# A change to a kernel

A Trainium2 kernel in Tile for eight cores. Each change is traced through the code before it is run; then its result is given, and at the end why.

## The inputs

From the reference program:

~~~python
D_MODEL = 1024
BATCH = 1
SEQ = 1024
DEPTH = 2
GRID_W = 64
CTX_LEN = 256
HEAD_DIM = 64
N_Q_HEADS = 16
N_KV_HEADS = 4
Q_PER_KV = N_Q_HEADS // N_KV_HEADS
D_ATTN = N_Q_HEADS * HEAD_DIM
D_KV = N_KV_HEADS * HEAD_DIM
D_LRU = D_MODEL
LRU_BLOCKS = 16
LRU_BLOCK = D_LRU // LRU_BLOCKS
CONV_W = 4
CONV_PAD_LEFT = 2
LRU_C = 8.0
ROPE_THETA = 10000.0
Q_BLOCK = 128
EPS = 1e-6
D_IN = 2 * D_ATTN + 2 * D_KV + 2 * D_LRU + 2 * D_MODEL
kernel_name = "hybrid_gqa_rglru_dit_trunk"
_drawn_inputs = setup_float32
def setup_float32(seed: int = 0) -> dict:
    key = jax.random.key(0)
    ks = jax.random.split(key, 20)
    def nrm(k, shape, s):
        return jax.random.normal(k, shape, jnp.float32) * s
    a0 = jax.random.uniform(ks[14], (DEPTH, 2, D_LRU), jnp.float32, minval=0.9, maxval=0.999)
    return {
        "x": nrm(ks[0], (BATCH, SEQ, D_MODEL), 1.0),
        "c": nrm(ks[1], (BATCH, D_MODEL), 1.0),
        "ctx": nrm(ks[2], (BATCH, CTX_LEN, D_MODEL), 1.0),
        "c_ctx": nrm(ks[3], (D_MODEL,), 1.0),
        "norm_g": 1.0 + nrm(ks[4], (DEPTH, D_MODEL), 0.05),
        "w_mod": nrm(ks[5], (DEPTH, D_MODEL, 3 * D_MODEL), 0.5 * D_MODEL ** -0.5),
        "b_mod": nrm(ks[6], (DEPTH, 3 * D_MODEL), 0.01),
        "w_in": nrm(ks[7], (DEPTH, D_MODEL, D_IN), D_MODEL ** -0.5),
        "q_norm_g": 1.0 + nrm(ks[8], (DEPTH, HEAD_DIM), 0.05),
        "k_norm_g": 1.0 + nrm(ks[9], (DEPTH, HEAD_DIM), 0.05),
        "conv_w": nrm(ks[10], (DEPTH, CONV_W, D_LRU), CONV_W ** -0.5),
        "conv_b": nrm(ks[11], (DEPTH, D_LRU), 0.01),
        "lru_gate_w": nrm(ks[12], (DEPTH, 2, 2, LRU_BLOCKS, LRU_BLOCK, LRU_BLOCK), LRU_BLOCK ** -0.5),
        "lru_gate_b": nrm(ks[13], (DEPTH, 2, 2, D_LRU), 0.01),
        "lru_lambda": jnp.log(a0) - jnp.log1p(-a0),
        "w_a_out": nrm(ks[15], (DEPTH, D_ATTN, D_MODEL), D_ATTN ** -0.5),
        "w_b_out": nrm(ks[16], (DEPTH, D_LRU, D_MODEL), D_LRU ** -0.5),
        "w_out": nrm(ks[17], (DEPTH, D_MODEL, D_MODEL), D_MODEL ** -0.5),
    }
def setup_float32(seed=0):
    import zlib
    import numpy as np
    out = dict(_drawn_inputs(seed))
    spreads = {}
    factors = {'ctx': 6.576,
     'c_ctx': 3.161,
     'norm_g': 3.872,
     'b_mod': 5.01,
     'q_norm_g': 8.0,
     'k_norm_g': 8.0,
     'conv_b': 8.0,
     'lru_gate_b': 8.0}
    for name, (base, spread) in spreads.items():
        noise = np.random.default_rng([zlib.crc32(name.encode()), seed]).standard_normal(out[name].shape)
        drawn = base * np.exp(spread * noise) if base else spread * noise
        out[name] = __import__('jax').numpy.asarray(drawn.astype(out[name].dtype))
    for name, factor in factors.items():
        out[name] = (out[name] * factor).astype(out[name].dtype)
    return out
def setup_inputs():
    return {k: jnp.asarray(v).astype(jnp.bfloat16) for k, v in setup_float32(0).items()}
~~~

## The kernel

This version passes the check below. Parts that the changes do not touch are left out, as marked.

~~~python
import numpy as np
import concourse.bass as bass
from concourse import mybir
AF = mybir.ActivationFunctionType
OP = mybir.AluOpType
AX = mybir.AxisListType
F32 = mybir.dt.float32
F16 = mybir.dt.float16
BF = mybir.dt.bfloat16
I32 = mybir.dt.int32
G8 = [list(range(8))]
EPS = 1e-6
def input_shard_spec():
    ax = ("core_a", "core_b", "hbm")
    return {"x": (None, ax, None), "ctx": (None, ax, None)}
def _rope_tables():
    freqs = 10000.0 ** (-np.arange(16, dtype=np.float64) / 16)
# ... lines 18 to 24 stand in the diff
        tab[:, t, 1] = np.sin(ang)
    return tab.reshape(128, 512)
def kernel(tc, ins, outs):
    nc = tc.nc
    pid = nc.sync.partition_id()
    kvh = pid // 2
    V, S, P, T = nc.vector, nc.scalar, nc.gpsimd, nc.tensor
# ... lines 32 to 37 left out
    id32_d = nc.inline_tensor(np.eye(128, dtype=np.float32), name="id32c")
# ... lines 39 to 41 left out
    with ExitStack() as st:
        sb = st.enter_context(tc.sbuf_pool(name="sb", bufs=1))
        sb3 = st.enter_context(tc.sbuf_pool(name="sb3", bufs=3))
        sb2 = st.enter_context(tc.sbuf_pool(name="sb2", bufs=2))
        ps_1 = st.enter_context(tc.psum_pool(name="ps_1", bufs=3))
# ... lines 47 to 59 left out
        def weave(*streams):
            for _ in wv(*streams):
                pass
        def pj():
            return ps_p.tile([128, 512], F32, name="pj", tag="pj")
        def s1t():
            return ps_1.tile([128, 512], F32, name="s1", tag="s1")
        def s2t():
            return ps_2.tile([128, 2, 256], F32, name="s2")
        csl = bass.ds(pid * 128, 128)
        prc = sb.tile([16, 128], BF, name="prc")
        pra = sb.tile([22, 128], BF, name="pra")
        prb = sb.tile([22, 128], BF, name="prb")
# ... lines 73 to 81 stand in the diff
        def load_wmod(l):
            wm = ins["w_mod"][l].rearrange("(k p) c -> p k c", p=128)
            return [nc.sync.dma_start(out=wmod[l][:, :, t, :], in_=wm[:, :, bass.ds(pid * 128 + t * 1024, 128)]) for t in range(3)]
        warm = sb.tile([128, 1], F32, name="warm")
# ... lines 86 to 94 stand in the diff
        nc.sync.dma_start(out=pra[0:16, :], in_=ins["norm_g"].rearrange("l (k p) -> (l k) p", p=128))
        def load_cols(l, dep1=None, dep2=None):
            wi = ins["w_in"][l].rearrange("(k p) c -> p k c", p=128)
            wt = sb.tile([128, 8, 384], BF, name="wt")
            wu = sb.tile([128, 8, 256], BF, name="wu")
            def ld(dst, src, dep=None):
# ... lines 101 to 118 stand in the diff
            for src, dep in zip((wi[:, :, 4608:5632], wi[:, :, 5632:6656],
                        ins["w_b_out"][l].rearrange("(k p) c -> p k c", p=128),
                        ins["w_a_out"][l].rearrange("(k p) c -> p k c", p=128),
                        ins["w_out"][l].rearrange("(k p) c -> p k c", p=128)), deps):
                w = sb3.tile([128, 8, 1024], BF, name="big")
# ... lines 124 to 126 left out
        cols = load_cols(0, dep1=True)
# ... lines 128 to 134 left out
        def newton(y, x, shape, tag):
            c = 0.703952253
            t = sb.tile(shape, F32, name=tag)
            V.tensor_scalar(out=t[:].bitcast(I32), in0=x.bitcast(I32), scalar1=1, scalar2=None, op0=OP.arith_shift_right)
            V.tensor_scalar(out=y.bitcast(I32), in0=t[:].bitcast(I32), scalar1=-1.0, scalar2=1595932665.0, op0=OP.mult, op1=OP.add)
            for m, a in ((-1.0, 2.38924456), (-0.5 * c * c * c, 1.5 * c)):
                V.tensor_tensor(out=t[:], in0=y, in1=y, op=OP.mult)
                V.scalar_tensor_tensor(out=t[:], in0=t[:], scalar=m, in1=x, op0=OP.mult, op1=OP.mult)
# ... lines 143 to 151 stand in the diff
        Gm, Sh, Gt = [], [], []
        def rsqrt_norm(xsq):
            p = s1t()
# ... lines 155 to 161 stand in the diff
        def mod_mm(l):
            mp = pj()
            for t in range(3):
                for k in range(8):
                    T.matmul(mp[:, t * 4:t * 4 + 4], lhsT=wmod[l][:, k, t, :], rhs=s4[:, k, :, :], start=k == 0, stop=k == 7)
            ms = sb.tile([128, 3, 2], F32, name=f"ms{l}")
            V.tensor_reduce(out=ms[:], in_=mp[:, 0:12].rearrange("p (t c h) -> p t c h", t=3, c=2), op=OP.add, axis=AX.X)
            V.tensor_tensor(out=ms[:], in0=ms[:], in1=pa[:, 32 + 3 * l:35 + 3 * l].unsqueeze(2).to_broadcast([128, 3, 2]), op=OP.add)
            return ms
        def mod_gather(l, ms):
            with tc.collective(replica_groups=G8, shared_outs=[modall[l][:]], sems=1) as cc:
                inc = cc.remote_dma_broadcast_einops(modall[l][:], ms[:], remote_sem=cc.sems[0], repeat="R p t c -> S p R t c")
                trig = cc.last_trigger
                cc.wait_inc(cc.sems[0], inc, acquire=[modall[l][:]])
            return trig
        def mod_use(l):
            g = sb.tile([128, 8, 2], F32, name=f"gm{l}")
            V.scalar_tensor_tensor(out=g[:], in0=modall[l][:, :, 1, :], scalar=1.0, in1=pa[:, 16 + 8 * l:24 + 8 * l].unsqueeze(2).to_broadcast([128, 8, 2]), op0=OP.add, op1=OP.mult)
            Gm.append(g)
            Sh.append(modall[l][:, :, 0, :])
        def mod_gate(l):
            gt = sb.tile([128, 8, 2], F32, name=f"gt{l}")
            V.tensor_scalar(out=gt[:], in0=modall[l][:, :, 2, :], scalar1=0.25, scalar2=None, op0=OP.mult)
# ... lines 185 to 192 stand in the diff
                cc.wait_inc(cc.sems[0], inc, acquire=[hall[:]])
            return hall, trig
        ET = mybir.EngineType
        order = {ET.PE, ET.DVE, ET.Activation}
        with tc.manual_schedule(engines=order):
            V.memset(ones[:], 1.0)
# ... lines 199 to 216 stand in the diff
            ct = sb.tile([128, 16], F32, name="ct")
            S.activation(ct[:], pa[:, 0:16], AF.Tanh, scale=0.5)
            cs = sb.tile([128, 16], F32, name="cs")
            V.scalar_tensor_tensor(out=cs[:], in0=ct[:], scalar=1.0, in1=pa[:, 0:16], op0=OP.add, op1=OP.mult)
# ... lines 221 to 225 left out
            pa_ps = ps_t.tile([128, 1024], BF, name="tp", tag="s1")
            T.transpose(pa_ps[:, 0:22], pra[:, :], idb[0:22, 0:22])
            V.tensor_copy(pa[:, 16:38], pa_ps[:, 0:22])
            ms0 = mod_mm(0)
            xn = sb.tile([128, 8, 160], F32, name="xn", tag="m1")
            times_rb(xn, xT)
# ... lines 232 to 252 stand in the diff
            after(nc.sync.dma_start(out=lg[b * 64:b * 64 + 64, :, b * 64:b * 64 + 64], in_=ins["lru_gate_w"].rearrange("l d g h i j -> h i (l d g) j")[bass.ds(pid * 2 + b, 1)][0]), trig)
        for i in load_wmod(1):
            after(i, trig)
        big = load_big(0, [trig] * 5)
        after(V.tensor_copy(gqk[:], gqkb[:]), h_last)
        V.tensor_scalar(out=gqk[:, 1, :, :], in0=gqk[:, 1, :, :], scalar1=0.125, scalar2=None, op0=OP.mult)
        def tables(l, eng, eng2):
            A = sb.tile([128, 9, 2, 64], F32, name="tabA")
            B = sb.tile([128, 8, 2, 64], F32, name="tabB")
            ng = sb.tile([128, 2, 64], F32, name="ng")
            eng.tensor_scalar(out=ng[:], in0=gqk[:, :, l, :], scalar1=-1.0, scalar2=0.0, op0=OP.mult, op1=OP.add)
# ... lines 264 to 276 left out
        tab = tables(0, V, P)
        upad = sb.tile([128, 1286], F16, name="upad")
# ... lines 279 to 285 left out
        pb_ps = ps_t.tile([128, 1024], BF, name="tp", tag="s1")
# ... lines 287 to 300 left out
        V.tensor_scalar(out=spb[:], in0=lam, scalar1=-1.0, scalar2=0.0, op0=OP.mult, op1=OP.max)
        V.tensor_tensor(out=spa[:], in0=spa[:], in1=spb[:], op=OP.add)
        V.tensor_scalar(out=spc[:, 0, :], in0=spa[:], scalar1=-4.0, scalar2=None, op0=OP.mult)
        V.tensor_scalar(out=spc[:, 1, :], in0=spa[:], scalar1=2.0, scalar2=None, op0=OP.mult)
        hgb = sb.tile([128, 8], F32, name="hgb")
        V.tensor_scalar(out=hgb[:], in0=pb[:, 10:18], scalar1=0.5, scalar2=None, op0=OP.mult)
        for l in range(2):
            last = l == 1
# ... lines 309 to 322 stand in the diff
            rk = sb.tile([128, 10], F32, name="rk")
            kdT = sb.tile([128, 1280], F16, name="kdT")
            kaT = sb.tile([128, 1280], F16, name="kaT")
            qT = sb.tile([128, 1280], F16, name="qT")
            def tpt():
                return ps_t.tile([128, 1024], F16, name="tp", tag="s1")
            def kvproj(tl):
                nt, i = len(tl), tl[0]
                p = s1t()
                pv = p[:].rearrange("p (t c) -> p t c", c=128)
# ... lines 333 to 356 left out
            def ktrans(tl):
                nt, i = len(tl), tl[0]
                tp = tpt()
                for t in range(nt):
                    T.transpose(tp[:, t * 128:(t + 1) * 128], kat[:, i + t, :], id16[:])
                for t in range(nt):
                    T.transpose(tp[64:128, 512 + t * 128:512 + (t + 1) * 128], kat[:, i + t, 0:64], id16[:])
                S.copy(kaT[:, i * 128:(i + nt) * 128], tp[:, 0:nt * 128])
                S.copy(kdT[64:128, i * 128:(i + nt) * 128], tp[64:128, 512:512 + nt * 128])
            ssq = sb.tile([128, 10, 2], F32, name="ssq")
            qr = sb.tile([128, 10, 2, 64], F32, name="qr", tag="m1")
# ... lines 368 to 377 stand in the diff
                    yield
                qs = pv[:, :, 0:128]
                sq = sb2.tile([128, 4, 64], F32, name="sqk")
                S.activation(sq[:].rearrange("p (t h) d -> p t (h d)", t=2), qs, AF.Square)
# ... lines 382 to 386 left out
                else:
                    t2 = sb2.tile([128, 4, 64], F32, name="t2")
                    for t in range(2):
                        ti = i - 2 + t
# ... lines 391 to 393 left out
                        b6 = tabB[:, ti, 1, :].rearrange("p (x s f) -> p x s f", x=2, s=2)
                        for s in range(2):
# ... lines 396 to 402 stand in the diff
                m = b - a
                rv = sb.tile([128, 4, 2], F32, name="rvq")
                V.tensor_scalar(out=rv[:, 0:m, :], in0=ssq[:, a:b, :], scalar1=1.0 / 64, scalar2=EPS, op0=OP.mult, op1=OP.add)
# ... lines 406 to 408 left out
                yield
                tp = tpt()
                for t in range(m):
                    T.transpose(tp[:, t * 128:(t + 1) * 128], qtok[:, a + t, :, :].rearrange("p h d -> p (h d)"), id16[:])
# ... lines 413 to 420 stand in the diff
            def pass1(tiles, keych):
                for i in tiles:
                    for cn, (k0, kn) in enumerate(keych):
                        pr = (s1t(), s1t())
# ... lines 425 to 432 left out
            def prep2(tiles):
# ... lines 434 to 444 left out
                tp = tpt()
# ... lines 446 to 450 left out
            def fin2(tiles):
                nt = len(tiles)
                W = nt * 128
                tp = tpt()
# ... lines 455 to 463 stand in the diff
                step = 512 // W
                for hd in range(2):
                    ov = None
# ... lines 467 to 484 left out
                    if ov is None:
                        ov = pj()[:, 0:260].rearrange("p (t d) -> p t d", d=65)
# ... lines 487 to 493 left out
            g0, g1, g2 = [2, 3, 4, 5], [6, 7, 8, 9], [0, 1]
            CH = [(0, 256), (256, 512), (768, 512)]
# ... lines 496 to 511 stand in the diff
                p = pj()
                for k in range(8):
# ... lines 514 to 521 stand in the diff
                    p = pj()
                    for j in range(4):
                        o_ = UOFF[cn] - 2 + j
                        T.matmul(p[:, 0:N], lhsT=dconv[:, l * 4 + j, :], rhs=upad[:, o_:o_ + N], start=j == 0, stop=j == 3)
                    S.activation(uc[:, t0:t0 + N], p[:, 0:N], AF.Identity, bias=pb[:, 8 + l:9 + l])
                    yield
            L = {}
            def gates(d):
                if d == 0:
                    L["tr"] = sb.tile([128, 2, 1280], F32, name="tr")
                    L["ti"] = sb.tile([128, 2, 1280], F16, name="ti", tag="ti")
# ... lines 533 to 544 left out
                P.tensor_scalar(out=ti_[:, d, :], in0=ti_[:, d, :], scalar1=1.0, scalar2=1.0, op0=OP.mult, op1=OP.add)
                P.tensor_tensor(out=ti_[:, d, :], in0=ti_[:, d, :], in1=uc[:], op=OP.mult)
                yield
# ... lines 548 to 555 stand in the diff
                    V.tensor_tensor(out=w_[:, d, :], in0=w_[:, d, :], in1=ti_[:, d, :], op=OP.mult)
                    if d == 0:
                        V.tensor_tensor_scan(tr[:, 0, :], a_[:, 0, :], w_[:, 0, :], 0.0, op0=OP.mult, op1=OP.add)
                        yield
                V.tensor_tensor_scan(tr[:, 1, 0:256][:, ::-1], a_[:, 1, 0:256][:, ::-1], w_[:, 1, 0:256][:, ::-1], 0.0, op0=OP.mult, op1=OP.add)
                V.tensor_tensor_scan(tr[:, 1, 256:1280][:, ::-1], a_[:, 1, 256:1280][:, ::-1], w_[:, 1, 256:1280][:, ::-1], tr[:, 1, 0:1], op0=OP.mult, op1=OP.add)
# ... lines 562 to 569 stand in the diff
                    inc = cc.remote_dma_broadcast_einops(dst[:], src[:], remote_sem=cc.sems[0], rearrange="R p S f -> S p R f")
                    trig = cc.last_trigger
                    cc.wait_inc(cc.sems[0], inc, acquire=[dst[:]])
                return trig
            def seq(*gens):
                for g in gens:
                    yield from g
            gmt = sb.tile([128, 16, 160], F16, name="gmt", tag="gmt")
            def gmerge():
# ... lines 579 to 694 stand in the diff
~~~

## The check

Each version is built for the chip and then run in the instruction-level simulator with its race detector on. The run must end, and the outputs must be finite and agree with the reference within bounds. A version can fail by a data race, a semaphore race, a deadlock, NaN or inf, wrong values, a read of memory that it has not written, or a refusal by the build. The simulator fills memory that was never written with NaN and refuses most reads of bytes that still belong to an earlier tile. Tile gives a tile its slot at its first write; tiles of one tag take their slots in the order in which the code first writes them, while other ready work may be reordered; a deadlock over slots is found when the kernel is built.

## Change 1, to the kernel above

~~~diff
--- before.py
+++ after.py
@@ -18,7 +18,7 @@
     p = np.arange(128)
     tab = np.zeros((128, 8, 2, 32), np.float32)
     for t in range(8):
-        rows = 2 * t + p // 64
+        rows = 2 * (2 * (t % 4) + p // 64) + t // 4
         cols = p % 64
         ang = np.concatenate([rows[:, None] * freqs, cols[:, None] * freqs], 1)
         tab[:, t, 0] = np.cos(ang)
@@ -73,9 +73,9 @@
         id32 = sb.tile([128, 128], F32, name="id32")
         id16 = sb.tile([128, 128], F16, name="id16")
         idb = sb.tile([128, 128], BF, name="idb")
-        xin = sb.tile([128, 1024], BF, name="xin", tag="zaA")
+        xin = sb.tile([128, 1024], BF, name="xin", tag="zsB")
         cin = sb.tile([32, 1024], BF, name="cin", tag="zaB")
-        wmod = [sb.tile([128, 8, 3, 128], BF, name=f"wmod{l}", tag="tr" if l == 0 else "a") for l in range(2)]
+        wmod = [sb.tile([128, 8, 3, 128], BF, name=f"wmod{l}", tag="tr" if l == 0 else "ti") for l in range(2)]
         rope = sb.tile([128, 8, 2, 32], F32, name="rope")
         gqk = sb.tile([128, 2, 2, 64], F32, name="gqk")
         gqkb = sb.tile([128, 2, 2, 64], BF, name="gqkb")
@@ -86,9 +86,9 @@
         V.memset(warm[:], 0.0)
         S.activation(warm[:], warm[:], AF.Tanh)
         nc.scalar.dma_start(out=xin[:], in_=ins["x"][0])
+        nc.scalar.dma_start(out=cin[:], in_=ins["ctx"][0])
+        nc.scalar.dma_start(out=id32[:], in_=id32_d[:, :])
         load_wmod(0)
-        nc.scalar.dma_start(out=id32[:], in_=id32_d[:, :])
-        nc.scalar.dma_start(out=cin[:], in_=ins["ctx"][0])
         nc.scalar.dma_start(out=prc[0:8, :], in_=ins["c"][0].rearrange("(k p) -> k p", p=128))
         nc.scalar.dma_start(out=prc[8:16, :], in_=ins["c_ctx"].rearrange("(k p) -> k p", p=128))
         nc.sync.dma_start(out=pra[16:22, :], in_=ins["b_mod"].rearrange("l (t c) -> (l t) c", t=3)[:, csl])
@@ -101,18 +101,18 @@
                 i = nc.sync.dma_start(out=dst, in_=src)
                 if dep is not None:
                     after(i, dep)
-            ld(wt[:, :, 64:128], wi[:, :, bass.ds(kvh * 64 + 1024, 64)])
-            ld(wt[:, :, 0:64], wi[:, :, bass.ds(kvh * 64 + 1280, 64)])
+            ld(wt[:, :, 64:128], wi[:, :, bass.ds(kvh * 64 + 1024, 64)], dep2)
+            ld(wt[:, :, 0:64], wi[:, :, bass.ds(kvh * 64 + 1280, 64)], dep2)
             def rest():
-                ld(wt[:, :, 128:256], wi[:, :, bass.ds(pid * 128, 128)], dep1)
-                ld(wt[:, :, 256:384], wi[:, :, bass.ds(pid * 128 + 1536, 128)], dep1)
+                ld(wt[:, :, 128:256], wi[:, :, bass.ds(pid * 128, 128)], dep2)
+                ld(wt[:, :, 256:384], wi[:, :, bass.ds(pid * 128 + 1536, 128)], dep2)
             def rest2(dep2):
                 ld(wu[:, :, 0:128], wi[:, :, bass.ds(pid * 128 + 2560, 128)], dep2)
                 ld(wu[:, :, 128:256], wi[:, :, bass.ds(pid * 128 + 3584, 128)], dep2)
             if dep1 is None:
                 rest()
-                rest2(None)
-            return wt, wu, rest, rest2
+            rest2(dep2)
+            return wt, wu
         def load_big(l, deps):
             wi = ins["w_in"][l].rearrange("(k p) c -> p k c", p=128)
             ws = []
@@ -143,9 +143,9 @@
                 V.scalar_tensor_tensor(out=y, in0=t[:], scalar=a, in1=y, op0=OP.add, op1=OP.mult)
         ones = sb.tile([128, 128], BF, name="ones")
         xT = sb.tile([128, 8, 160], F32, name="xT0")
-        xsq = sb.tile([128, 8, 160], BF, name="xsq", tag="zsB")
-        rb = sb.tile([128, 160], F32, name="rb")
-        xv = sb.tile([128, 160], F32, name="xv")
+        xsq = sb.tile([128, 8, 160], BF, name="xsq", tag="w")
+        rb = sb.tile([128, 160], F32, name="rb", tag="kdT")
+        xv = sb.tile([128, 160], F32, name="xv", tag="kaT")
         pa = sb.tile([128, 38], F32, name="pa")
         modall = [sb.tile([128, 8, 3, 2], F32, name=f"modall{l}") for l in range(2)]
         s4 = sb.tile([128, 8, 2, 2], F16, name="s4")
@@ -155,7 +155,7 @@
             for k in range(8):
                 T.matmul(p[:, 0:160], lhsT=ones[:], rhs=xsq[:, k, :], start=k == 0, stop=k == 7)
             V.tensor_scalar(out=xv[:], in0=p[:, 0:160], scalar1=1.0 / 1024, scalar2=EPS, op0=OP.mult, op1=OP.add)
-            newton(rb[:], xv[:], [128, 160], "xnt")
+            newton(rb[:], xv[:], [128, 160], "qT")
         def times_rb(out, x):
             for eng, a, b in ((V, 0, 2), (P, 6, 8), (V, 2, 4), (V, 4, 6)):
                 eng.tensor_tensor(out=out[:, a:b, :], in0=x[:, a:b, :], in1=rb[:].unsqueeze(1).to_broadcast([128, b - a, 160]), op=OP.mult)
@@ -185,8 +185,9 @@
             Gt.append(gt)
         def bc32(ap):
             return ap.unsqueeze(2).to_broadcast([128, 8, 32])
-        def send_h(Hown):
-            hall = sb.tile([128, 8, 8, 160], F16, name="hall", tag="hall")
+        def send_h(Hown, hf):
+            w = Hown.shape[2]
+            hall = sb.tile([128, 8, 8, w], F16, name=f"hall{hf}", tag=f"hall{hf}")
             with tc.collective(replica_groups=G8, shared_outs=[hall[:]], sems=1) as cc:
                 inc = cc.remote_dma_broadcast_einops(hall[:], Hown[:], remote_sem=cc.sems[0], repeat="R p k f -> S p R k f")
                 trig = cc.last_trigger
@@ -199,18 +200,14 @@
             V.tensor_copy(idb[:], id32[:])
             xq = [ps_1.tile([128, 1024], BF, name="xq", tag="s1") for _ in range(2)]
             for k in range(8):
-                T.transpose(xq[k // 4][:, (k % 4) * 128:(k % 4 + 1) * 128], xin[:, k * 128:(k + 1) * 128], idb[:])
-            xqv = [x[:, 0:512].rearrange("p (k f) -> p k f", k=4) for x in xq]
-            S.activation(xsq[:, 0:4, 0:128], xqv[0], AF.Square)
-            V.tensor_copy(xT[:, 4:8, 0:128], xqv[1])
-            S.activation(xsq[:, 4:8, 0:128], xqv[1], AF.Square)
-            V.tensor_copy(xT[:, 0:4, 0:128], xqv[0])
-            cq = ps_1.tile([128, 1024], BF, name="xq", tag="s1")
-            for k in range(8):
-                T.transpose(cq[:, k * 32:(k + 1) * 32], cin[:, k * 128:(k + 1) * 128], idb[0:32, 0:32])
-            cqv = cq[:, 0:256].rearrange("p (k f) -> p k f", k=8)
-            S.activation(xsq[:, :, 128:160], cqv, AF.Square)
-            V.tensor_copy(xT[:, :, 128:160], cqv)
+                o = xq[k // 4][:, (k % 4) * 192:(k % 4 + 1) * 192]
+                T.transpose(o.rearrange("p (h f) -> p h f", h=2)[:, :, 0:64], xin[:, k * 128:(k + 1) * 128], idb[:])
+                T.transpose(o[:, 64:96], cin[:, k * 128:(k + 1) * 128], idb[0:32, 0:32])
+            xqv = [x[:, 0:768].rearrange("p (k f) -> p k f", k=4)[:, :, 0:160] for x in xq]
+            S.activation(xsq[:, 0:4, :], xqv[0], AF.Square)
+            V.tensor_copy(xT[:, 4:8, :], xqv[1])
+            S.activation(xsq[:, 4:8, :], xqv[1], AF.Square)
+            V.tensor_copy(xT[:, 0:4, :], xqv[0])
             pa_ps = ps_t.tile([128, 1024], BF, name="tp", tag="s1")
             T.transpose(pa_ps[:, 0:16], prc[:, :], idb[0:16, 0:16])
             V.tensor_copy(pa[:, 0:16], pa_ps[:, 0:16])
@@ -232,21 +229,23 @@
         mtrig = mod_gather(0, ms0)
         with tc.manual_schedule(engines=order):
             mod_use(0)
-            h = sb.tile([128, 8, 160], F16, name="hown")
-            for k in range(8):
-                if k < 5:
-                    h_last = V.tensor_scalar(out=h[:, k, 0:128], in0=xn[:, k, 0:128], scalar1=Gm[0][:, k, 0:1], scalar2=Sh[0][:, k, 0:1], op0=OP.mult, op1=OP.add)
-                else:
-                    S.activation(h[:, k, 0:128], xn[:, k, 0:128], AF.Identity, scale=Gm[0][:, k, 0:1], bias=Sh[0][:, k, 0:1])
+            hA = sb.tile([128, 8, 96], F16, name="hA")
+            hB = sb.tile([128, 8, 64], F16, name="hB")
             hc_t = sb.tile([128, 8, 32], F32, name="hc_t")
-            P.tensor_tensor(out=hc_t[:], in0=xn[:, :, 128:160], in1=bc32(Gm[0][:, :, 1]), op=OP.mult)
-            P.tensor_tensor(out=h[:, :, 128:160], in0=hc_t[:], in1=bc32(Sh[0][:, :, 1]), op=OP.add)
-        hall, trig = send_h(h)
+            P.tensor_tensor(out=hc_t[:], in0=xn[:, :, 64:96], in1=bc32(Gm[0][:, :, 1]), op=OP.mult)
+            P.tensor_tensor(out=hA[:, :, 64:96], in0=hc_t[:], in1=bc32(Sh[0][:, :, 1]), op=OP.add)
+            for h_, a in ((hA, 0), (hB, 96)):
+                for k in range(8):
+                    if k < 5:
+                        h_last = V.tensor_scalar(out=h_[:, k, 0:64], in0=xn[:, k, a:a + 64], scalar1=Gm[0][:, k, 0:1], scalar2=Sh[0][:, k, 0:1], op0=OP.mult, op1=OP.add)
+                    else:
+                        S.activation(h_[:, k, 0:64], xn[:, k, a:a + 64], AF.Identity, scale=Gm[0][:, k, 0:1], bias=Sh[0][:, k, 0:1])
+        hallA, trig = send_h(hA, 0)
+        hallB, trig = send_h(hB, 1)
         V.tensor_copy(id16[:], id32[:])
         mod_gate(0)
         for dst, src in ((cols[0][:, :, 128:256], 0), (cols[0][:, :, 256:384], 1536)):
             after(nc.sync.dma_start(out=dst, in_=ins["w_in"][0].rearrange("(k p) c -> p k c", p=128)[:, :, bass.ds(pid * 128 + src, 128)]), trig)
-        cols[3](trig)
         lg = sb.tile([128, 8, 128], BF, name="lg")
         V.memset(lg[:], 0.0)
         for b in range(2):
@@ -309,14 +308,25 @@
             tabA, tabB = tab
             wt, wu = cols[0], cols[1]
             wgA, wgB, wb, wa, wo = big
-            n = 128 if last else 160
+            nA = 64 if last else 96
+            n = nA + 64
             i0 = 2 if last else 0
             hcx = sb.tile([128, 8, 256], F16, name="hcx", tag="w")
-            V.tensor_copy(hcx[:].rearrange("p k (r f) -> p k r f", r=8), hall[:, :, :, 128:160].rearrange("p r k f -> p k r f"))
+            V.tensor_copy(hcx[:].rearrange("p k (r f) -> p k r f", r=8), hallA[:, :, :, 64:96].rearrange("p r k f -> p k r f"))
             def htile(i, k):
-                return hall[:, i - 2, k, 0:128] if i >= 2 else hcx[:, k, i * 128:(i + 1) * 128]
+                if i < 2:
+                    return hcx[:, k, i * 128:(i + 1) * 128]
+                return hk[(i - 2) // 4][:, k, (i - 2) % 4 * 128:(i - 2) % 4 * 128 + 128]
+            hk = {}
+            def relay(hf):
+                hk[hf] = t = sb.tile([128, 8, 512], F16, name=f"hk{hf}", tag=("tr", "a")[hf])
+                src = (hallA, hallB)[hf]
+                for k in (0, 4):
+                    V.tensor_copy(t[:, k:k + 4, :].rearrange("p k (r f) -> p k r f", r=8), src[:, :, k:k + 4, 0:64].rearrange("p r k f -> p k r f"))
             def hchunk(cn, k):
-                return hcx[:, k, :] if cn == 0 else hall[:, 4 * (cn - 1):4 * cn, k, 0:128]
+                return hcx[:, k, :] if cn == 0 else (hallA, hallB)[cn - 1][:, :, k, 0:64]
+            def halfview(ap, cn):
+                return ap.rearrange("p (r h f) -> p r h f", r=8, h=2)[:, :, cn - 1, :]
             ssk = sb.tile([128, 10], F32, name="ssk")
             kr = sb.tile([128, 10, 64], F32, name="kr")
             rvk = sb.tile([128, 10], F32, name="rvk")
@@ -368,10 +378,11 @@
             qtok = sb.tile([128, 10, 2, 64], F16, name="qtok", tag="mT")
             qat = sb.tile([128, 10, 2, 128], F16, name="qat")
             sga = sb.tile([128, 10, 128], F16, name="sga")
-            gac = sb.tile([128, 10, 128], F16, name="gac", tag="zsA")
-            def qproj(i):
-                p = pj()
-                pv = p[:].rearrange("p (t c) -> p t c", c=256)
+            def s2f():
+                return s2t()[:].rearrange("p a f -> p (a f)")
+            def qproj(i, pool=pj):
+                p = pool()
+                pv = (p if pool is s2f else p[:]).rearrange("p (t c) -> p t c", c=256)
                 for t in range(2):
                     for k in range(8):
                         T.matmul(pv[:, t, :], lhsT=htile(i + t, k), rhs=wt[:, k, 128:384], start=k == 0, stop=k == 7)
@@ -396,7 +407,7 @@
                             V.tensor_tensor(out=t6[:, :, :, s, :], in0=s6[:, :, :, 1 - s, :], in1=b6[:, :, s, :].unsqueeze(1).to_broadcast([128, 2, 2, 16]), op=OP.mult)
                     P.tensor_tensor(out=qr[:, i:i + 2, :, :].rearrange("p t h d -> p (t h) d"), in0=qr[:, i:i + 2, :, :].rearrange("p t h d -> p (t h) d"), in1=t2[:], op=OP.add)
                 S.activation(sga[:, i:i + 2, :], pv[:, :, 128:256], AF.Tanh, scale=0.5)
-                S.copy(gac[:, i:i + 2, :], pv[:, :, 128:256])
+                V.scalar_tensor_tensor(out=sga[:, i:i + 2, :], in0=sga[:, i:i + 2, :], scalar=1.0, in1=pv[:, :, 128:256], op0=OP.add, op1=OP.mult)
                 yield
             def qfinish(tl):
                 a, b = tl[0], tl[-1] + 1
@@ -413,8 +424,6 @@
                 S.copy(qT[:, a * 128:b * 128], tp[:, 0:m * 128])
                 P.tensor_copy(qat[:, a:b, :, 0:64], qtok[:, a:b, :, :])
                 P.tensor_copy(qat[:, a:b, :, 64:127], qtok[:, a:b, :, 0:63])
-                P.tensor_scalar(out=sga[:, a:b, :], in0=sga[:, a:b, :], scalar1=1.0, scalar2=1.0, op0=OP.mult, op1=OP.add)
-                P.tensor_tensor(out=sga[:, a:b, :], in0=sga[:, a:b, :], in1=gac[:, a:b, :], op=OP.mult)
                 yield
             ztok = sb.tile([128, 10, 128], F16, name="ztok")
             nm = sb.tile([128, 10, 3, 2], F32, name="nm")
@@ -455,9 +464,9 @@
                 for t, i in enumerate(tiles):
                     T.transpose(tp[:, t * 128:(t + 1) * 128], ztok[:, i, :], id16[:])
                 if tiles[0] >= 2:
-                    V.tensor_copy(zsA[:, tiles[0] - 2:tiles[0] - 2 + nt, 0:128], tp[:, 0:W].rearrange("p (t f) -> p t f", f=128))
+                    V.tensor_copy(zsA[tiles[0] // 6][:, :, 0:64], tp[:, 0:W].rearrange("p (r f) -> p r f", f=64))
                 else:
-                    V.tensor_copy(zsA[:, :, 128:160], tp[:, 0:256].rearrange("p (r f) -> p r f", f=32))
+                    V.tensor_copy(zsA[0][:, :, 64:96], tp[:, 0:256].rearrange("p (r f) -> p r f", f=32))
             def pass2(tiles, nk, qf):
                 nt = len(tiles)
                 W = nt * 128
@@ -496,16 +505,18 @@
             UOFF = [2, 261, 773]
             uc = sb.tile([128, 1280], F16, name="uc")
             sgb = sb.tile([128, 1280], F16, name="sgb")
-            gbc = sb.tile([128, 1280], F16, name="gbc", tag="zsB")
             c0 = 256 if last else 0
             def uproj(cn):
                 t0, N = CH[cn]
-                p = pj()
+                p = s2f()
                 for k in range(8):
                     T.matmul(p[:, 0:N], lhsT=wu[:, k, 0:128], rhs=hchunk(cn, k), start=k == 0, stop=k == 7)
                     if k == 3:
                         yield
-                S.copy(upad[:, UOFF[cn]:UOFF[cn] + N], p[:, 0:N])
+                if cn == 0:
+                    S.copy(upad[:, 2:258], p[:, 0:256])
+                else:
+                    S.copy(halfview(upad[:, 261:1285], cn), p.rearrange("p (r f) -> p r f", f=64))
                 yield
             def gbproj(cn):
                 t0, N = CH[cn]
@@ -514,8 +525,9 @@
                     T.matmul(p[:, 0:N], lhsT=wu[:, k, 128:256], rhs=hchunk(cn, k), start=k == 0, stop=k == 7)
                     if k == 3:
                         yield
-                S.activation(sgb[:, t0:t0 + N], p[:, 0:N], AF.Tanh, scale=0.5)
-                S.copy(gbc[:, t0:t0 + N], p[:, 0:N])
+                sg, pv = (sgb[:, 0:256], p[:, 0:256]) if cn == 0 else (halfview(sgb[:, 256:1280], cn), p[:].rearrange("p (r f) -> p r f", f=64))
+                S.activation(sg, pv, AF.Tanh, scale=0.5)
+                V.scalar_tensor_tensor(out=sg, in0=sg, scalar=1.0, in1=pv, op0=OP.add, op1=OP.mult)
                 yield
             def conv():
                 for cn, (t0, N) in enumerate(CH):
@@ -548,8 +560,6 @@
             def lru_tail():
                 tr, ti_, a_ = L["tr"], L["ti"], L["a"]
                 w_ = sb.tile([128, 2, 1280], F16, name="w", tag="w")
-                P.tensor_scalar(out=sgb[:, c0:], in0=sgb[:, c0:], scalar1=1.0, scalar2=1.0, op0=OP.mult, op1=OP.add)
-                P.tensor_tensor(out=sgb[:, c0:], in0=sgb[:, c0:], in1=gbc[:, c0:], op=OP.mult)
                 for d in range(2):
                     V.scalar_tensor_tensor(out=w_[:, d, :], in0=a_[:, d, :], scalar=1.0, in1=tr[:, d, :], op0=OP.add, op1=OP.mult)
                     yield
@@ -562,8 +572,9 @@
                 yield
                 V.tensor_tensor(out=tr[:, 0, c0:], in0=tr[:, 0, c0:], in1=tr[:, 1, c0:], op=OP.add)
                 if not last:
-                    V.tensor_tensor(out=zsB[:, :, 128:160], in0=tr[:, 0, 0:256].rearrange("p (r f) -> p r f", r=8), in1=sgb[:, 0:256].rearrange("p (r f) -> p r f", r=8), op=OP.mult)
-                V.tensor_tensor(out=zsB[:, :, 0:128], in0=tr[:, 0, 256:].rearrange("p (r f) -> p r f", r=8), in1=sgb[:, 256:].rearrange("p (r f) -> p r f", r=8), op=OP.mult)
+                    V.tensor_tensor(out=zsB[:, :, 64:96], in0=tr[:, 0, 0:256].rearrange("p (r f) -> p r f", r=8), in1=sgb[:, 0:256].rearrange("p (r f) -> p r f", r=8), op=OP.mult)
+                for cn in (1, 2):
+                    V.tensor_tensor(out=zsB[:, :, (0, nA)[cn - 1]:][:, :, 0:64], in0=halfview(tr[:, 0, 256:], cn), in1=halfview(sgb[:, 256:], cn), op=OP.mult)
                 yield
             def a2a(dst, src):
                 with tc.collective(replica_groups=G8, shared_outs=[dst[:]], sems=1) as cc:
@@ -579,116 +590,170 @@
                 for c in range(0, 16, 2):
                     p = pj()
                     for e in range(2):
-                        for k in range(8):
-                            T.matmul(p[:, e * n:e * n + n], lhsT=(wgA if c < 8 else wgB)[:, k, (c % 8 + e) * 128:(c % 8 + e + 1) * 128], rhs=h[:, k, 0:n], start=k == 0, stop=k == 7)
+                        for o, w_, h_ in ((0, nA, hA), (nA, 64, hB)):
+                            for k in range(8):
+                                T.matmul(p[:, e * n + o:e * n + o + w_], lhsT=(wgA if c < 8 else wgB)[:, k, (c % 8 + e) * 128:(c % 8 + e + 1) * 128], rhs=h_[:, k, 0:w_], start=k == 0, stop=k == 7)
                     S.activation(gmt[:, c:c + 2, 0:n], p[:, 0:2 * n].rearrange("p (e f) -> p e f", e=2), AF.Tanh, scale=0.5)
                     yield
             def run(*gens):
                 for _ in seq(*gens):
                     pass
-            if last:
-                run(gmerge())
-            for tl in (g0, g1, g2):
+            zsA = [sb.tile([128, 8, w], F16, name=f"zsA{hf}", tag=f"zsA{hf}") for hf, w in ((0, nA), (1, 64))]
+            zaA = [sb.tile([128, 8, w], F16, name=f"zaA{hf}", tag=f"zaA{hf}") for hf, w in ((0, nA), (1, 64))]
+            zsB = sb.tile([128, 8, n], F16, name="zsB", tag="zsB")
+            zaB = sb.tile([128, 8, n], F16, name="zaB", tag="zaB")
+            M = {}
+            COL = ((0, nA), (nA, n))
+            def yb():
+                M["m1"] = m1 = sb.tile([128, 8, 160], F16, name="m1h", tag="mT")
+                M["mT"] = sb.tile([128, 8, 160], F16, name="mT", tag="uc")
+                for c0_, c1_ in ((0, 3), (3, 6), (6, 8)):
+                    p = pj()
+                    pv = p[:, 0:(c1_ - c0_) * n].rearrange("p (c f) -> p c f", f=n)
+                    for c in range(c0_, c1_):
+                        for k in range(8):
+                            T.matmul(pv[:, c - c0_, :], lhsT=wb[:, k, c * 128:(c + 1) * 128], rhs=zaB[:, k, :], start=k == 0, stop=k == 7)
+                    V.scalar_tensor_tensor(out=m1[:, c0_:c1_, 0:n], in0=gmt[:, 8 + c0_:8 + c1_, 0:n], scalar=1.0, in1=pv, op0=OP.add, op1=OP.mult)
+                    yield
+            def ya(hf):
+                a, b = COL[hf]
+                m1, mT = M["m1"], M["mT"]
+                for g in range(2):
+                    p = pj()
+                    pv = p[:, 0:4 * (b - a)].rearrange("p (c f) -> p c f", c=4)
+                    for c in range(4):
+                        for k in range(8):
+                            T.matmul(pv[:, c, :], lhsT=wa[:, k, (4 * g + c) * 128:(4 * g + c + 1) * 128], rhs=zaA[hf][:, k, :], start=k == 0, stop=k == 7)
+                    c4 = slice(4 * g, 4 * g + 4)
+                    m2 = sb2.tile([128, 4, 96], F16, name="m2")
+                    V.scalar_tensor_tensor(out=m2[:, :, 0:b - a], in0=gmt[:, c4, a:b], scalar=1.0, in1=pv, op0=OP.add, op1=OP.mult)
+                    V.tensor_tensor(out=mT[:, c4, a:b], in0=m1[:, c4, a:b], in1=m2[:, :, 0:b - a], op=OP.add)
+                    yield
+            def bcl(ap, w, m=4):
+                return ap.unsqueeze(2).to_broadcast([128, m, w])
+            def wo_h(hf, out):
+                a, b = COL[hf]
+                w = b - a
+                x0 = 96 * hf
+                mT = M["mT"]
+                xsq = sb.tile([128, 8, w], BF, name=f"xsq{hf}", tag=f"zsA{hf}")
+                xn = sb.tile([128, 8, w], F32, name=f"xn{hf}", tag=("qat", "rope")[hf])
+                parts = [(0, 64, 0)] + ([(64, 96, 1)] if hf == 0 else [])
+                for g in range(2):
+                    p = pj()
+                    pv = p[:, 0:4 * w].rearrange("p (c f) -> p c f", c=4)
+                    c4 = slice(4 * g, 4 * g + 4)
+                    for c in range(4):
+                        for k in range(8):
+                            T.matmul(pv[:, c, :], lhsT=wo[:, k, (4 * g + c) * 128:(4 * g + c + 1) * 128], rhs=mT[:, k, a:b], start=k == 0, stop=k == 7)
+                    for c in range(4):
+                        for u, v, q in parts:
+                            xo = xT[:, 4 * g + c, x0 + u:x0 + v]
+                            V.scalar_tensor_tensor(out=xo, in0=pv[:, c, u:v], scalar=Gt[0][:, 4 * g + c, q:q + 1], in1=xo, op0=OP.mult, op1=OP.add)
+                    S.activation(xsq[:, c4, :], xT[:, c4, x0:x0 + w], AF.Square)
+                    for u, v, q in parts:
+                        P.tensor_tensor(out=xn[:, c4, u:v], in0=xT[:, c4, x0 + u:x0 + v], in1=bcl(Gm[1][:, c4, q], v - u), op=OP.mult)
+                    yield
+                p = s1t() if hf == 0 else pj()
+                for k in range(8):
+                    T.matmul(p[:, 0:w], lhsT=ones[:], rhs=xsq[:, k, :], start=k == 0, stop=k == 7)
+                xv_ = sb.tile([128, w], F32, name=f"xv{hf}")
+                rb_ = sb.tile([128, w], F32, name=f"rb{hf}")
+                V.tensor_scalar(out=xv_[:], in0=p[:, 0:w], scalar1=1.0 / 1024, scalar2=EPS, op0=OP.mult, op1=OP.add)
+                newton(rb_[:], xv_[:], [128, w], f"xnt{hf}")
+                yield
+                for eng, u, v in ((V, 0, 2), (P, 6, 8), (V, 2, 4), (V, 4, 6)):
+                    eng.tensor_tensor(out=xn[:, u:v, :], in0=xn[:, u:v, :], in1=rb_[:].unsqueeze(1).to_broadcast([128, v - u, w]), op=OP.mult)
+                h_ = sb.tile([128, 8, w], F16, name=("hA", "hB")[hf])
+                if hf == 0:
+                    P.tensor_tensor(out=h_[:, :, 64:96], in0=xn[:, :, 64:96], in1=bc32(Sh[1][:, :, 1]), op=OP.add)
+                for k in range(8):
+                    if k in (2, 4, 6, 7):
+                        S.activation(h_[:, k, 0:64], xn[:, k, 0:64], AF.Identity, bias=Sh[1][:, k, 0:1])
+                    else:
+                        V.tensor_scalar(out=h_[:, k, 0:64], in0=xn[:, k, 0:64], scalar1=Sh[1][:, k, 0:1], scalar2=None, op0=OP.add)
+                out.append((h_,) + send_h(h_, hf))
+                yield
+            def xgate():
+                M["xg"] = xg = sb.tile([128, 3, 512], F32, name="xg", tag="a")
+                for q in range(3):
+                    p = pj()
+                    for k in range(8):
+                        o = p[(k // 4) * 64:(k // 4) * 64 + 64, (k % 4) * 128:(k % 4 + 1) * 128]
+                        if q < 2:
+                            T.transpose(o, xT[:, k, 96 * q:96 * q + 64], id32[:])
+                        else:
+                            T.matmul(o, lhsT=Gt[1][:, k, 0:1].to_broadcast([128, 64]), rhs=id32[:], start=True, stop=True)
+                    S.copy(xg[:, q, :], p[:])
+                    yield
+            def wo_out(hf):
+                a, b = COL[hf]
+                mT, xg = M["mT"], M["xg"]
+                p = pj()
+                for k in range(8):
+                    for e in range(2):
+                        T.matmul(p[e * 64:e * 64 + 64, :], lhsT=mT[:, k, a:b], rhs=wo[:, k, e * 512:(e + 1) * 512], start=k == 0, stop=k == 7)
+                tmp = sb.tile([128, 512], F32, name="otmp", tag="qat")
+                V.tensor_tensor(out=tmp[:], in0=p[:], in1=xg[:, 2, :], op=OP.mult)
+                oown = sb.tile([128, 512], BF, name=f"oown{hf}", tag=f"zsA{hf}")
+                V.tensor_tensor(out=oown[:], in0=tmp[:], in1=xg[:, hf, :], op=OP.add)
+                oall = sb.tile([128, 8, 512], BF, name=f"oall{hf}", tag=f"hall{hf}")
+                with tc.collective(replica_groups=G8, shared_outs=[oall[:]], sems=1) as cc:
+                    inc = cc.remote_dma_broadcast_einops(oall[:], oown[:], remote_sem=cc.sems[0], repeat="R p f -> S p R f")
+                    cc.wait_inc(cc.sems[0], inc, acquire=[oall[:]])
+                ov = outs[0][0].rearrange("(r h f) c -> h f r c", h=2, f=64)[hf]
+                for e in range(2):
+                    (nc.sync if e == 0 else nc.scalar).dma_start(out=ov[:, :, e * 512:(e + 1) * 512], in_=oall[e * 64:e * 64 + 64, :, :])
+                yield
+            relay(0)
+            run(uproj(1), uproj(0))
+            for tl in (g2, g0):
                 kvproj(tl)
-            run(qproj(2), qproj(4))
-            for tl in (g0, g1, g2):
+            run(qproj(2, s2f), qproj(4, s2f), qfinish(g0))
+            for tl in (g2, g0):
                 ktrans(tl)
-            run(qfinish(g0), uproj(1), uproj(2), uproj(0))
+            relay(1)
+            run(uproj(2))
+            kvproj(g1)
+            ktrans(g1)
             p1g0, p1g1 = pass1(g0, kch), pass1(g1, kch)
             if not last:
                 ms1 = mod_mm(1)
             qf_g1 = qfinish(g1)
-            weave((p1g0, 12), (seq(qproj(6), qproj(8), islice(qf_g1, 1), conv(), gates(0), gates(1)), 24))
+            weave((p1g0, 12), (seq(conv(), qproj(6), qproj(8), gates(0), islice(qf_g1, 1), gates(1)), 24))
             run(qf_g1)
             S.activation(L["tr"][:], L["tr"][:], AF.Sqrt, scale=0.25)
             qf0 = prep2(g0)
-            side = [gbproj(1)] + ([] if last else [qproj(0), qfinish(g2), gbproj(0)]) + [gbproj(2)]
-            weave((pass2(g0, 10, qf0), 20), (p1g1, 12), (seq(*side), 4 if last else 11))
             if not last:
                 mod_gather(1, ms1)
                 mod_use(1)
                 mod_gate(1)
-                tab = tables(1, P, P)
-            zsA = sb.tile([128, 8, n], F16, name="zsA", tag="zsA")
-            zsB = sb.tile([128, 8, n], F16, name="zsB", tag="zsB")
-            zaA = sb.tile([128, 8, n], F16, name="zaA", tag="zaA")
-            zaB = sb.tile([128, 8, n], F16, name="zaB", tag="zaB")
-            qf1 = prep2(g1)
-            p2g1 = pass2(g1, 10, qf1)
-            side = [(lru_tail(), 6)]
+            side = [gbproj(1), gbproj(2)]
             if not last:
                 def ctx_attn():
                     yield from pass1(g2, [(0, 256)])
                     yield from pass2(g2, 2, prep2(g2))
-                    fin2(g2)
-                side += [(ctx_attn(), 4), (gmerge(), 8)]
-            weave((p2g1, 20), *side)
+                side = [gbproj(1), gbproj(0), gbproj(2), qproj(0), qfinish(g2), ctx_attn()]
+            weave((pass2(g0, 10, qf0), 20), (p1g1, 12), (lru_tail(), 6), (seq(*side), 4 if last else 15), (gmerge(), 8))
+            if not last:
+                tab = tables(1, P, P)
+                fin2(g2)
             fin2(g0)
             a2a(zaB, zsB)
+            ztrig = a2a(zaA[0], zsA[0])
+            qf1 = prep2(g1)
+            if not last:
+                cols = load_cols(1, dep2=ztrig)
+                nxt = []
+                side = seq(yb(), ya(0), wo_h(0, nxt))
+            else:
+                side = seq(xgate(), yb(), ya(0), wo_out(0))
+            weave((pass2(g1, 10, qf1), 20), (side, 9))
             fin2(g1)
-            ztrig = a2a(zaA, zsA)
-            m1 = sb.tile([128, 8, 160], F32, name="m1")
-            def yb():
-                for c in range(8):
-                    p = pj()
-                    for k in range(8):
-                        T.matmul(p[:, 0:n], lhsT=wb[:, k, c * 128:(c + 1) * 128], rhs=zaB[:, k, :], start=k == 0, stop=k == 7)
-                    V.scalar_tensor_tensor(out=m1[:, c, 0:n], in0=gmt[:, 8 + c, 0:n], scalar=1.0, in1=p[:, 0:n], op0=OP.add, op1=OP.mult)
-                    yield
-            run(yb())
-            mT = sb.tile([128, 8, 160], F16, name="mT", tag="mT")
-            for c in range(8):
-                p = pj()
-                for k in range(8):
-                    T.matmul(p[:, 0:n], lhsT=wa[:, k, c * 128:(c + 1) * 128], rhs=zaA[:, k, :], start=k == 0, stop=k == 7)
-                m2 = sb2.tile([128, 160], F32, name="m2")
-                V.scalar_tensor_tensor(out=m2[:, 0:n], in0=gmt[:, c, 0:n], scalar=1.0, in1=p[:, 0:n], op0=OP.add, op1=OP.mult)
-                V.tensor_tensor(out=mT[:, c, 0:n], in0=m1[:, c, 0:n], in1=m2[:, 0:n], op=OP.add)
+            a2a(zaA[1], zsA[1])
             if not last:
-                xsq = sb.tile([128, 8, 160], BF, name="xsq", tag="zsB")
-                xn = sb.tile([128, 8, 160], F32, name="xn", tag="m1")
-                for c in range(8):
-                    p = pj()
-                    for k in range(8):
-                        T.matmul(p[:, 0:160], lhsT=wo[:, k, c * 128:(c + 1) * 128], rhs=mT[:, k, :], start=k == 0, stop=k == 7)
-                    V.scalar_tensor_tensor(out=xT[:, c, 0:128], in0=p[:, 0:128], scalar=Gt[0][:, c, 0:1], in1=xT[:, c, 0:128], op0=OP.mult, op1=OP.add)
-                    V.scalar_tensor_tensor(out=xT[:, c, 128:160], in0=p[:, 128:160], scalar=Gt[0][:, c, 1:2], in1=xT[:, c, 128:160], op0=OP.mult, op1=OP.add)
-                    S.activation(xsq[:, c, :], xT[:, c, :], AF.Square)
-                    P.tensor_scalar(out=xn[:, c, 0:128], in0=xT[:, c, 0:128], scalar1=Gm[1][:, c, 0:1], scalar2=0.0, op0=OP.mult, op1=OP.add)
-                    P.tensor_scalar(out=xn[:, c, 128:160], in0=xT[:, c, 128:160], scalar1=Gm[1][:, c, 1:2], scalar2=0.0, op0=OP.mult, op1=OP.add)
-                cols = load_cols(1)
-                rsqrt_norm(xsq)
-                times_rb(xn, xn)
-                h = sb.tile([128, 8, 160], F16, name="hown")
-                P.tensor_tensor(out=h[:, :, 128:160], in0=xn[:, :, 128:160], in1=bc32(Sh[1][:, :, 1]), op=OP.add)
-                for k in range(8):
-                    if k in (2, 4, 6, 7):
-                        S.activation(h[:, k, 0:128], xn[:, k, 0:128], AF.Identity, bias=Sh[1][:, k, 0:1])
-                    else:
-                        V.tensor_scalar(out=h[:, k, 0:128], in0=xn[:, k, 0:128], scalar1=Sh[1][:, k, 0:1], scalar2=None, op0=OP.add)
-                hall, trig = send_h(h)
-                big = load_big(1, [ztrig, ztrig, trig, trig, trig])
+                run(ya(1), wo_h(1, nxt))
+                (hA, hallA, _), (hB, hallB, trig) = nxt
+                big = load_big(1, [trig] * 5)
             else:
-                oown = sb.tile([128, 1024], BF, name="oown", tag="ztok")
-                oall = sb.tile([128, 2, 8, 512], BF, name="oall", tag="hall")
-                xg = sb.tile([128, 2, 1024], F32, name="xg", tag="a")
-                for b in range(2):
-                    p = pj()
-                    p2 = pj()
-                    for e in range(4):
-                        k = b * 4 + e
-                        T.transpose(p[:, e * 128:(e + 1) * 128], xT[:, k, 0:128], id32[:])
-                        T.matmul(p2[:, e * 128:(e + 1) * 128], lhsT=Gt[1][:, k, 0:1].to_broadcast([128, 128]), rhs=id32[:], start=True, stop=True)
-                    S.copy(xg[:, 0, b * 512:(b + 1) * 512], p[:])
-                    S.copy(xg[:, 1, b * 512:(b + 1) * 512], p2[:])
-                for b in range(2):
-                    p = pj()
-                    for k in range(8):
-                        T.matmul(p[:], lhsT=mT[:, k, 0:128], rhs=wo[:, k, b * 512:(b + 1) * 512], start=k == 0, stop=k == 7)
-                    tmp = sb.tile([128, 512], F32, name="otmp", tag="qat")
-                    V.tensor_tensor(out=tmp[:], in0=p[:], in1=xg[:, 1, b * 512:(b + 1) * 512], op=OP.mult)
-                    V.tensor_tensor(out=oown[:, b * 512:(b + 1) * 512], in0=tmp[:], in1=xg[:, 0, b * 512:(b + 1) * 512], op=OP.add)
-                    with tc.collective(replica_groups=G8, shared_outs=[oall[:, b, :, :]], sems=1) as cc:
-                        inc = cc.remote_dma_broadcast_einops(oall[:, b, :, :], oown[:, b * 512:(b + 1) * 512], remote_sem=cc.sems[0], repeat="R p f -> S p R f")
-                        cc.wait_inc(cc.sems[0], inc, acquire=[oall[:, b, :, :]])
-                    (nc.sync if b == 0 else nc.scalar).dma_start(out=outs[0][0].rearrange("(r p) c -> p r c", p=128)[:, :, b * 512:(b + 1) * 512], in_=oall[:, b, :, :])
+                run(ya(1), wo_out(1))
~~~

### Trace

1. Hunks in order.
- `_rope_tables`: row index per tile.
- Tags: `xin`→"zsB", `wmod1`→"ti".
- DMA order of `cin` and `id32`.
- `load_cols`: `dep2` on all loads, returns two tiles.
- `xsq`→"w", `rb`/`xv`→"kdT"/"kaT", newton temp→"qT".
- `send_h(Hown, hf)`: tags `hall0`/`hall1`.
- Input transposes: 192-column groups in two banks.
- `hA` (96) and `hB` (64) replace `h`.
- `relay` copies to `hk`, tags "tr"/"a"; `halfview` added.
- `qproj` takes a pool; `gac`, `gbc` go, their product moves to V straight from PSUM.
- `fin2`, `uproj`, `gbproj` and the `zsB` writes use halves.
- `lru_tail` loses two P ops on `sgb`.
- The tail is rebuilt: `yb`, `ya`, `wo_h`, `xgate`, `wo_out`; `lru_tail`, `gmerge` and `ctx_attn` join the `pass2(g0)` weave.

2. Does the rope row match the new tile order? Position p of tile t holds core r = 2*(t%4)+p//64, half t//4, column p%64. Token is r*128+(t//4)*64+p%64, so the grid row is 2r+t//4, which is the new formula. For t=5, p=70: r=3, row 7. It matches `relay`'s `(r f)` layout.

3. Input transposes. `o` is 192 wide; with h=2 the rows are 96 apart, so x goes to 0:64 and 96:160, ctx to 64:96. Four groups end at column 768 of 1024 bf16, within one bank. The PSUM page asks that two-byte transposes have even runs starting on 4-byte boundaries: runs of 64 and 32 at even columns satisfy it. `xqv` reads 0:160 of each group, all written. `xT` then has A 0:64, ctx 64:96, B 96:160, as `hA`, `hB` and `wo_h`'s `x0 = 96 * hf` expect.

4. `load_cols(0, dep1=True)` leaves columns 128:384 of `wt` to the DMAs that follow `send_h`, and `rest2(None)` loads `wu`. In layer 1 `dep1` is None, so `rest()` runs with `dep2`. All parts are loaded. `cols[3]` is no longer called.

5. `hk[0]` takes "tr" and is read by `kvproj(g0)`, `qproj(2)`, `qproj(4)`, all before `gates(0)` writes `L["tr"]`. `hk[1]` takes "a" and is last read by `qproj(8)`, which precedes `gates(0)` in the `seq`. `wmod1` in "ti" is read by `mod_mm(1)` before that same weave.

6. `uproj`: `halfview(upad[:, 261:1285], cn)` is [128,8,64], and the PSUM operand has that shape too. Conv chunk 1 spans both halves; `run(uproj(2))` is before `conv()`. Pads 0:2, 258:261 and 1285 are untouched.

7. Slot "w" in layer 0: `lru_tail`'s first step writes `w_`, while `hcx` in the same slot is still wanted by `gbproj(0)` (`hchunk(0,k)`) and `qproj(0)` (`htile(0,k)`), both later in the weave. Is that a slot cycle? `w_` waits for those matmuls. They need `wu`, `wt`, `hcx` and `pj` banks, and the earlier `pj` tiles of the weave come from `pass2(g0)`, the `gbproj` calls and `gmerge`, none of which reads `w_`. Other ready work may be reordered past the blocked V op, so no cycle shows in the printed lines.

8. `sgb` now is final only after `gbproj`'s V op, and `lru_tail` reads it in the same weave. Which is emitted first? Count the yields. `lru_tail`: next 1 does d=0 `scalar_tensor_tensor`; next 2 the multiply and forward scan; next 3 d=1's first op; next 4 the multiply and both reverse scans; next 5 the add and the `zsB` writes, reading `halfview(sgb[:, 256:], 1)` and `(…, 2)`. It is entered as `(lru_tail(), 6)`. `gbproj` yields at `k == 3` and at the end, so two nexts each.

9. Layer 0: side is `gbproj(1), gbproj(0), gbproj(2), …` with 15. `sgb` is complete after next 6, about 0.4 of the weave. `lru_tail`'s next 5 falls at 4/6 to 5/6. The reads come after the writes.

10. Layer 1: side is `[gbproj(1), gbproj(2)]` with 4. The write of half 2 is in next 4 of 4. The body of `wv` is left out, so three proportional readings are tried.
- By steps done over total: lru next 5 has 4/6 = 0.667, gb next 4 has 3/4 = 0.75.
- By finishing share: 5/6 = 0.833 against 4/4 = 1.
- Paced by the 20-step stream: lru next 5 at step 14 or 17, gb next 4 at 15 or 20.

In each, `zsB`'s second half is traced before `gbproj(2)` writes `sgb`. The old code ran `gbproj(2)` in an earlier weave, and that order is gone.

11. What do those bytes hold? `sgb = sb.tile([128, 1280], F16, name="sgb")` is a new tile in layer 1, in a pool of one buffer. Its first write is `gbproj(1)`, into half 1 only. Half 2 of this tile has no writer before the read; the bytes are layer 0's `sgb`. Here Tile adds no dependency that would order the read behind a write that is traced later. The read is of another tile's data.

12. Remaining places. `zsB`: cn=1 to 0:64, cn=2 to nA:nA+64, ctx to 64:96 only in layer 0, so every column is written. `fin2` uses index 2//6=0 and 6//6=1. `xsq0` and `oown0` in `zsA0` come after `a2a(zaA[0], zsA[0])`; `mT` in "uc" (2560 bytes each) comes after `uc`'s readers. `xn0` and `otmp` in "qat" follow `prep2(g1)`; its body is partly left out.

13. `wo_out` opens two accumulation groups in one bank, on partitions 0:64 and 64:128. The PSUM page states that groups in different quadrants are independent, so `start` on one does not clear the other. `gmerge`'s and `ya`'s groups within a bank run one after another, each complete before the next starts.

14. Weighing. Layout, PSUM groups and tag reuse hold up. The finding is step 10: in the last layer `lru_tail` reads `sgb`'s second half before its writer is traced, under each pacing tried. The slot wait of step 7 is a lesser possibility of deadlock. If the stale read went unnoticed, the result would be wrong values. The forecast is a refused read of bytes belonging to the earlier `sgb`; the unseen weave body is the main doubt.

Verdict before the run: it reads memory that it has not written, or goes out of bounds (chance of passing: 17 in 100).

### Result

The version read memory that it had not written, or went out of bounds.

~~~text
concourse.bass_interp.WorkerFailure: Worker process crashed during simulation: 1 (exit code 1), 2 (exit code 1), 3 (exit code 1), 4 (exit code 1), 5 (exit code 1), 6 (exit code 1), 7 (exit code 1), 8 (exit code 1)
Worker 1 raised RuntimeError: Attempt to read data for sbuf tensor sgb_2350 (id: 217) accessed memory that's potentially conflicting with
- sgb_395 (line 507, id: 77)
(The other workers' errors are in this exception's `raised`, and on stderr.)
~~~

## Trying a fix

Steps 10 and 11 found it: `sgb_2350` (id 217) is layer 1's `sgb`, and `sgb_395` (line 507, id 77) is layer 0's, whose bytes its second half still holds. The repair must trace `gbproj(2)` before `lru_tail`'s last step, whatever `wv` does; one sequential stream guarantees that.

~~~diff
--- before.py
+++ after.py
@@ -729,11 +729,11 @@
                 mod_use(1)
                 mod_gate(1)
-            side = [gbproj(1), gbproj(2)]
+            side = [(seq(gbproj(1), gbproj(2), lru_tail()), 10)]
             if not last:
                 def ctx_attn():
                     yield from pass1(g2, [(0, 256)])
                     yield from pass2(g2, 2, prep2(g2))
-                side = [gbproj(1), gbproj(0), gbproj(2), qproj(0), qfinish(g2), ctx_attn()]
-            weave((pass2(g0, 10, qf0), 20), (p1g1, 12), (lru_tail(), 6), (seq(*side), 4 if last else 15), (gmerge(), 8))
+                side = [(lru_tail(), 6), (seq(gbproj(1), gbproj(0), gbproj(2), qproj(0), qfinish(g2), ctx_attn()), 15)]
+            weave((pass2(g0, 10, qf0), 20), (p1g1, 12), *side, (gmerge(), 8))
             if not last:
                 tab = tables(1, P, P)
~~~

In layer 1 `seq` exhausts both `gbproj` generators, four yields, before `lru_tail` starts, so both halves of `sgb` have writers before `zsB` reads them. Layer 0 keeps its streams and order, and no tile grows. The last layer's `pj` tiles are met in another interleaving, with a small risk of a slot cycle. The larger risk is a second fault in `xgate`, `wo_out` or the values, which the refused read hid. Chance of passing: 77 in 100.

The patched version was refused by the build.

~~~text
(Matmult: I-3467)Source Kernel "test_kernel:timed_kernel"File "kernel.py",line 684 [INTERNAL_ERROR] [NCC_IBIR151] PSUM partition on transpose matrix multiplication outputs must be 0, got partition 64 instead! - Please open a support ticket at https:/issues/new. You may also be able to obtain more information using the 'XLA_IR_DEBUG' and 'XLA_HLO_DEBUG' environment variables.
~~~

### A second try, on top of the first

The new message does not name `sgb`; whether the first fault is gone likely follows but is not stated. It shows another fault, which the first one had hidden. Line 684, counted from the hunk header `+590`, is the `T.transpose` in `xgate`, a line the change added. Its `o` starts at partition `(k // 4) * 64`: 0 for k 0 to 3, 64 for k 4 to 7, the partition refused. `ktrans` also starts at 64, but with two-byte `kat`, and passed before the change; this `xT` is float32. The repair must keep the two 64-partition halves that `wo_out` reads in `xg`. A plain matmul of the `xT` slice with `id32` gives that transpose at the same place, in the form the `q == 2` branch and `wo_out` already use. No other printed float32 transpose starts at 64.

~~~diff
--- before.py
+++ after.py
@@ -682,5 +682,5 @@
                         o = p[(k // 4) * 64:(k // 4) * 64 + 64, (k % 4) * 128:(k % 4 + 1) * 128]
                         if q < 2:
-                            T.transpose(o, xT[:, k, 96 * q:96 * q + 64], id32[:])
+                            T.matmul(o, lhsT=xT[:, k, 96 * q:96 * q + 64], rhs=id32[:], start=True, stop=True)
                         else:
                             T.matmul(o, lhsT=Gt[1][:, k, 0:1].to_broadcast([128, 64]), rhs=id32[:], start=True, stop=True)
~~~

The output is 64 partitions by 128 columns, each value being one `xT` entry times 1.0, so only rounding far below the bfloat16 output can differ. Each of the eight matmuls is a complete group on its own columns and half, so clearing bits by `start` harms no finished data. The risk is that the build refuses something else at partition 64, such as the sibling float32 matmul, or that the outputs miss the bounds. Chance of passing: 84 in 100.

The patched version passed the check.

The run confirms the pair of patches: no refused read of `sgb` and no refusal at line 684; it was not run on a chip. The first try cures its fault by code order, giving up the interleaving of `lru_tail` with `gbproj` in the last layer. That is more order than the fault needs, since only the last step of `lru_tail` reads `sgb`. Layer 0 still rests on the weights 6 and 15. The second gives up the transpose for a matmul. That float32 is what the build objects to remains an inference.

## Why change 1 failed

Rule, from the check's text: most reads of bytes that still belong to an earlier tile are refused. `sgb` has one buffer and is made anew in each layer, and tracing order gives a read no dependency on a write that comes later. The earlier passing kernel ran `gbproj(2)` in the weave before the one holding `lru_tail`.

The second fault has its rule in the build's message: the PSUM output of a transpose must start at partition 0. The float32 transposes of `xgate` for `k` 4 to 7 broke it. `ktrans` writes two-byte transposes at 64 and was accepted, so the rule as met here is likely narrower than the message's words. The earlier kernel's float32 transposes of `xT` wrote `p[:, ...]`, from partition 0. An ordinary matmul with `id32` is not held to it.

A chip would be harmed by the first fault: by the code's order `zsB`'s second half would be gated with the first layer's values (not run).

The trace in hindsight. The deciding steps that hold are 8, 10 and 11. Step 10 rested on the left-out body of `wv`; the result shows its ordering, not the real pacing, and the patched version does not depend on that in the last layer. Steps 12 and 13 went through the rebuilt tail but did not ask whether `xgate`'s transposes may start at partition 64, which the build refused once the first fault was mended. So step 14's "Layout, PSUM groups and tag reuse hold up" claimed too much: the placement of those outputs in PSUM does not hold up. The doubt in step 7, `w_` taking the slot of `hcx` in the first layer, is settled for the build: the patched version keeps those lines and weights there and passed.

To carry over. When generators that write and read one tile are moved into one weave, either put the writer before the reader in one sequence, or compute from the weights and yields which resumption writes each part and which reads it, separately for every layer whose side list or weight differs. For each new transpose, also check the start partition of its PSUM output.
